# A change to a kernel

A Trainium2 kernel in Tile. Each change is traced through the code before it is run; then its result is given, and at the end why.

## The inputs

From the reference program:

~~~python
D_MODEL = 1024
BATCH = 1
SEQ = 512
DEPTH = 1
DEC_BATCH = 1
DEC_SEQ = 256
PAST_LEN = 128
N_META = 16
NORM_EPS = 1e-6
SSM_WIDTH = D_MODEL // 2
SSM_GROUP = 16
SSM_GROUPS = SSM_WIDTH // SSM_GROUP
SSM_STATE = 64
SSM_DT_MIN = 1e-3
SSM_DT_MAX = 1e-1
RET_HEADS = 4
RET_QK_DIM = 128
RET_V_DIM = 2 * RET_QK_DIM
RET_QK_WIDTH = RET_HEADS * RET_QK_DIM
RET_V_WIDTH = RET_HEADS * RET_V_DIM
RET_CHUNK = 128
ROPE_BASE = 10000.0
D_FF = ((-(-8 * D_MODEL // 3) + 255) // 256) * 256
IN_SPLITS = (SSM_WIDTH, RET_QK_WIDTH, RET_QK_WIDTH, RET_V_WIDTH, RET_V_WIDTH, D_MODEL, D_MODEL)
IN_WIDTH = sum(IN_SPLITS)
IN_SPLIT_POINTS = tuple(sum(IN_SPLITS[:i + 1]) for i in range(len(IN_SPLITS) - 1))
kernel_name = "hybrid_s5_retention_encoder"
_drawn_inputs = setup_inputs
def setup_inputs(seed: int = 0) -> dict:
    key = jax.random.key(seed)
    ks = jax.random.split(key, 24)
    f32 = jnp.float32
    def normal(k, shape):
        return jax.random.normal(k, shape, f32)
    def dense(k, fan_in, fan_out):
        return normal(k, (DEPTH, fan_in, fan_out)) * fan_in ** -0.5
    def gain(k, shape):
        return 1.0 + 0.02 * normal(k, shape)
    ssm_shape = (DEPTH, 2, SSM_GROUPS, SSM_STATE)
    b_shape = (DEPTH, 2, SSM_GROUPS, SSM_STATE, SSM_GROUP)
    c_shape = (DEPTH, 2, SSM_GROUPS, SSM_GROUP, SSM_STATE)
    n_idx = jnp.arange(SSM_STATE, dtype=f32)
    heads = jnp.arange(RET_HEADS, dtype=f32)
    decay_init = jnp.log(2.0 ** (5.0 + heads) - 1.0)
    return {
        "x_prompt": normal(ks[0], (BATCH, SEQ, D_MODEL)),
        "x_sample": normal(ks[1], (DEC_BATCH, DEC_SEQ, D_MODEL)),
        "meta_tokens": 0.5 * normal(ks[2], (N_META, D_MODEL)),
        "norm_mix_g": gain(ks[3], (DEPTH, D_MODEL)),
        "w_in": dense(ks[4], D_MODEL, IN_WIDTH),
        "ssm_lam_re": -0.5 + 0.01 * normal(ks[5], ssm_shape),
        "ssm_lam_im": jnp.pi * n_idx + 0.01 * normal(ks[6], ssm_shape),
        "ssm_log_step": jax.random.uniform(ks[7], (DEPTH, 2, SSM_GROUPS), f32,
                                           math.log(SSM_DT_MIN), math.log(SSM_DT_MAX)),
        "ssm_b_re": normal(ks[8], b_shape) * (2 * SSM_GROUP) ** -0.5,
        "ssm_b_im": normal(ks[9], b_shape) * (2 * SSM_GROUP) ** -0.5,
        "ssm_c_re": 0.5 * normal(ks[10], c_shape),
        "ssm_c_im": 0.5 * normal(ks[11], c_shape),
        "ssm_d": normal(ks[12], (DEPTH, SSM_WIDTH)),
        "w_ssm_glu": dense(ks[13], SSM_WIDTH, 2 * D_MODEL),
        "ret_decay_logit": decay_init + 0.01 * normal(ks[14], (DEPTH, 2, RET_HEADS)),
        "w_ret_out": dense(ks[15], RET_V_WIDTH, D_MODEL),
        "w_out": dense(ks[16], D_MODEL, D_MODEL),
        "norm_ffn_g": gain(ks[17], (DEPTH, D_MODEL)),
        "w_ffn_in": dense(ks[18], D_MODEL, 2 * D_FF),
        "w_ffn_out": dense(ks[19], D_FF, D_MODEL),
        "norm_final_g": gain(ks[20], (D_MODEL,)),
    }
def setup_inputs(seed=0):
    import zlib
    import numpy as np
    out = dict(_drawn_inputs(seed))
    spreads = {}
    factors = {'norm_mix_g': 3.965, 'ssm_lam_re': 8.0, 'norm_ffn_g': 4.087, 'norm_final_g': 2.958}
    for name, (base, spread) in spreads.items():
        noise = np.random.default_rng([zlib.crc32(name.encode()), seed]).standard_normal(out[name].shape)
        drawn = base * np.exp(spread * noise) if base else spread * noise
        out[name] = jnp.asarray(drawn.astype(out[name].dtype))
    for name, factor in factors.items():
        out[name] = (out[name] * factor).astype(out[name].dtype)
    return out
~~~

## The kernel

This version passes the check below. Parts that the changes do not touch are left out, as marked.

~~~python
import math
from collections import deque
import concourse.bass as bass
import concourse.tile as tile
from concourse import mybir
from concourse.masks import make_identity
F32 = mybir.dt.float32
F32R = mybir.dt.float32r
I32 = mybir.dt.int32
AF = mybir.ActivationFunctionType
ALU = mybir.AluOpType
PSUM = bass.MemoryType.PSUM
DRAM = bass.MemoryType.DRAM
D = 1024
NM = 16
SP = 512
SS = 256
NT = SP + SS
NA = NT + NM
KT = D // 128
H = 4
DV = 256
G = 32
DFF = 2816
KF = DFF // 128
EPS = 1e-6
MAGIC = 12582912.0
QSCALE = 128 ** -0.5
SPILL = 10
WR = 3
WH = 6
EARLY = (1, 2)
AH = 6
WARM = 24
NPLAIN = 20
NC = 3
# ... lines 37 to 46 stand in the diff
Y_T = (72, 3.91)
N0 = 11
def build(nc, tc, I, O):
    V = nc.vector
    A = nc.scalar
    P = nc.gpsimd
    T = nc.tensor
    def pool(name, bufs=1, side=None, space=None):
        kw = {}
        if space is not None:
            kw["space"] = space
        if side is not None:
            kw["side"] = side
        if space is not DRAM:
            kw["reuse_waits"] = "tile"
        return tc.tile_pool(name=name, bufs=bufs, **kw)
    def raw(t):
        return t.bitcast(F32)
    def mm3(out, l, r, start, stop):
        T.matmul(out, l[0], r[0], start=start, stop=False)
        T.matmul(out, l[0], r[1], start=False, stop=False)
        T.matmul(out, l[1], r[0], start=False, stop=stop)
    def mm(out, l, r, start=True, stop=True):
        T.matmul(out, l, r, start=start, stop=stop)
    def tt(e, out, a, b, op):
        e.tensor_tensor(out=out, in0=a, in1=b, op=op)
    def ts(e, out, a, s1, op0, s2=None, op1=None):
        if op1 is None:
            e.tensor_scalar(out=out, in0=a, scalar1=s1, scalar2=None, op0=op0)
        else:
            e.tensor_scalar(out=out, in0=a, scalar1=s1, scalar2=s2, op0=op0, op1=op1)
    def stt(out, a, s, b, op0, op1):
        V.scalar_tensor_tensor(out=out, in0=a, scalar=s, in1=b, op0=op0, op1=op1)
    def act(out, a, f, **kw):
        A.activation(out=out, in_=a, func=f, **kw)
    C3, C4 = P, P
    MUL, ADD, SUB = ALU.mult, ALU.add, ALU.subtract
    ctx = []
    def enter(cm):
        p = cm.__enter__()
        ctx.append(cm)
        return p
    def leave(cm):
        ctx.remove(cm)
        cm.__exit__(None, None, None)
    dr = enter(pool("dr", space=DRAM))
    uscr = dr.tile([512, 8, 99], F32, name="uscr")
    yscr = dr.tile([512, 8, 97], F32, name="yscr")
    kdscr = dr.tile([G, 16, 15, 16], F32, name="kdscr")
    fbscr = dr.tile([G // 4, 128, 2, 4, 128], F32, name="fbscr")
    kqscr = dr.tile([2 * H, 128, NA], F32, name="kqscr")
    vscr = dr.tile([H, 128, 6, DV], F32, name="vscr")
    vmscr = dr.tile([H, NM, DV], F32, name="vmscr")
    zscr = dr.tile([H, 128, 6, DV], F32, name="zscr")
    tabscr = dr.tile([H, 128, 6, 256], F32, name="tabscr")
    gascr = dr.tile([KT, 128, NT], F32, name="gascr")
    gbscr = dr.tile([KT, 128, NT], F32, name="gbscr")
    pp_cm = pool("pp", bufs=2, space=PSUM)
    pp = enter(pp_cm)
    p1_cm = pool("p1", bufs=4, space=PSUM)
    p1 = enter(p1_cm)
    def pair():
        return pp.tile([128, 2, 512], F32, name="pair", tag="pair")
    def single():
        return p1.tile([128, 512], F32, name="single", tag="single")
    cp = enter(pool("cp"))
    ident = cp.tile([128, 128], F32, name="ident")
    make_identity(nc, ident)
    mhalf = cp.tile([128, 8], F32, name="mhalf")
    P.memset(mhalf, -0.5)
    zero8 = cp.tile([128, 8], F32, name="zero8")
    P.memset(zero8, 0.0)
    wk = enter(pool("wk"))
    def load(src, p=None):
        if p is None:
            r = wk.tile([128, 1024], F32, name="wraw", tag="wraw", bufs=WR)
        else:
            r = p.tile([128, 1024], F32, name="wrax", tag="wrax")
        nc.sync.dma_start(out=r, in_=src)
        return r
# ... lines 127 to 158 left out
    gp = hp = ha = pb = None
# ... lines 160 to 168 left out
    def weights():
        for i in range(NPLAIN):
            yield from plain(i)
        for i in range(12):
            yield from units.pop(i) if i in units else pair_unit(i)
        for j in range(44, len(srcs)):
            yield from plain(j)
# ... lines 176 to 311 left out
    def s5_params():
# ... lines 313 to 317 left out
        yield from pexp(dt, G)
# ... lines 319 to 321 left out
        def magnitude():
            tt(V, mag, lr, dt, MUL)
            yield
            yield from pexp(mag, G)
        def angle():
# ... lines 327 to 330 left out
            yield from chain(
# ... lines 332 to 356 left out
            yield from together(sine(), cosine())
            for _ in range(2):
                s2, c2t = tmp(), tmp()
                yield from chain(
# ... lines 361 to 365 left out
        def denominator():
            yield from chain(
# ... lines 368 to 371 left out
        yield from together(angle(), magnitude(), denominator())
# ... lines 373 to 391 left out
        def inputs():
            t1, t2, t3, t4, cr, ci, nr = (tmp() for _ in range(7))
            ai = pw[:, 1, 1, :]
            yield from chain(
# ... lines 396 to 416 left out
        yield from together(inputs(), powers())
# ... lines 418 to 602 left out
    def e_lane():
        def transposed(e):
            et = s5.tile([128, 2, BK, 128], F32, name="et", tag="et", bufs=2)
            for ri in range(2):
                ps = single()
                for g in range(BK):
                    T.transpose(ps[:, g * 128:(g + 1) * 128],
                                e[ri][:, g, 1:9].rearrange("p t h -> p (t h)"), ident)
                act(et[:, ri].rearrange("p g c -> p (g c)"), ps, AF.Copy)
            return et
        es = {0: gbank(0, pwE, 0, Bb, False)}
        ets = {}
        yield
        es[1] = gbank(1, pwE, 0, Bb, False)
        ets[0] = transposed(es[0])
        V.memset(X[64:128, :, :, 0:2], 0.0)
        V.memset(X[64:128, :, :, 66:67], 0.0)
        yield
        for b in range(NB):
            if b + 2 < NB:
                es[b + 2] = gbank(b + 2, pwE, 0, Bb, False)
            if b + 1 < NB:
                ets[b + 1] = transposed(es.pop(b + 1))
            yield
            et = ets.pop(b)
            for g2 in range(BK // 2):
                ps = single()
                psv = ps[:, :396].rearrange("p (g r c) -> p r g c", g=2, r=2)
                for gg in range(2):
                    g = g2 * 2 + gg
                    for ri in range(2):
                        mm(psv[:, ri, gg], et[:, ri, g, :], Vt[:, b * BK + g, :])
                gs = slice(b * BK + g2 * 2, b * BK + g2 * 2 + 2)
                act(X[0:64, :, gs, :], psv[0:64], AF.Copy)
                act(X[64:128, :, gs, 2:66], psv[64:128, :, :, 65:1:-1], AF.Copy)
                V.tensor_copy(out=X[64:128, :, gs, 67:99], in_=psv[64:128, :, :, 98:66:-1])
            if b == NB - 3:
                late_params()
            yield
    def scan_lane():
        Xf = X.rearrange("p r g c -> p (r g) c")
        A8f = A8.rearrange("p k r g -> p k (r g)")
        def step(dst, src, nseq, parts):
            pr = s5.tile([128, 2, 2, 64], F32, name="prod", tag="prod", bufs=1)
            pv = pr[:parts, :nseq]
            sh = [parts, nseq, 2, 64]
            def seqs(s0):
                a = Xf[:parts, :, s0:s0 + 65 * (nseq - 1) + 1:65] if nseq > 1 else Xf[:parts, :, s0:s0 + 1]
                return a.rearrange("p x s -> p s x")
            tt(V, pv, seqs(src)[:, :, None, :].to_broadcast(sh),
               A8f[:parts, None].to_broadcast(sh), MUL)
            d = seqs(dst)
            tt(V, d, d, pv[:, :, 0, :], ADD)
            dv = (X[:parts, :, :, dst:dst + 65 * (nseq - 1) + 1:65] if nseq > 1
                  else X[:parts, :, :, dst:dst + 1])
            sw = pv[:, :, 1, :].rearrange("p s (r g) -> p s r g", r=2)[:, :, ::-1, :]
            tt(V, dv.rearrange("p r g s -> p s r g"), dv.rearrange("p r g s -> p s r g"), sw, ADD)
        step(1, 0, 1, 64)
        V.tensor_copy(out=X[0:64, :, :, 66:67], in_=X[0:64, :, :, 1:2])
        yield
        for i in range(63):
            step(2 + i, 1 + i, 2 if i < 31 else 1, 128)
            yield
    tabled = [0]
    def table_lane():
        bms = [s5t.tile([128, 2, BK, 48], F32, name=f"bm{i}") for i in range(2)]
        for bm in bms:
            P.memset(bm, 0.0)
        fs, kss = {}, {}
        for b in range(NB + 2):
            tabled[0] = b - 1
            if b < NB:
                gs = slice(b * BK, (b + 1) * BK)
                fs[b] = gbank(b, pwF, 1, Cc, True)
                bm = bms[b % 2]
                for ri in range(2):
                    act(bm[0:64, ri, :, 0:16], Bb[0:64, ri, gs], AF.Copy)
                    act(bm[64:128, ri, :, 16:32], Bb[64:128, ri, gs], AF.Copy)
                    act(bm[:, ri, :, 32:48], Bb[:, ri, gs], AF.Copy)
            if b > 1:
                gs = slice((b - 2) * BK, (b - 1) * BK)
                ks = kss.pop(b - 2)
                k0 = ks[32:48, :, 0, :]
                tt(V, k0, k0, Dg[32:48, :, gs].rearrange("p h g -> p g h"), ADD)
                kd = kdscr[gs].rearrange("g h l k -> h g l k")
                nc.sync.dma_start(out=kd[:, :, 0:7], in_=ks[16:32, :, 2:9])
                nc.sync.dma_start(out=kd[:, :, 7:8], in_=ks[32:48, :, 0:1])
                nc.sync.dma_start(out=kd[:, :, 8:15], in_=ks[0:16, :, 1:8])
            if 0 < b < NB + 1:
                f, bm = fs.pop(b - 1), bms[(b - 1) % 2]
                for ri in range(2):
                    nc.sync.dma_start(out=fbscr[b - 1, :, ri], in_=f[ri][:, :, 1:9].rearrange("p g t h -> p g (t h)"))
                ks = s5t.tile([48, BK, 9, 16], F32, name="ks", tag="ks", bufs=2)
                for g2 in range(BK // 2):
                    ps = single()
                    psv = ps[:48, :288].rearrange("p (g c) -> p g c", g=2)
                    for gg in range(2):
                        g = g2 * 2 + gg
                        for ri in range(2):
                            mm(psv[:, gg], bm[:, ri, g, :],
                               f[ri][:, g].rearrange("p t h -> p (t h)"), ri == 0, ri == 1)
                    act(ks[:, g2 * 2:g2 * 2 + 2].rearrange("p g j h -> p g (j h)"), psv, AF.Copy)
                kss[b - 1] = ks
            yield
    GK = 2 * math.sqrt(2 / math.pi)
    def y_lane():
        def tables(b):
            while tabled[0] <= b:
                next(lanes["s"])
# ... lines 712 to 734 left out
        for _ in lanes["r"]:
# ... lines 736 to 748 left out
                    mm(psv[:, g], fb[:, 0, g, :], sy[:, 0, g, :], False, False)
                    mm(psv[:, g], fb[:, 1, g, :], sy[:, 1, g, :], False, True)
                pss[b] = psv
                if b + 2 < NB:
                    fbs[b + 2] = load_f(b + 2)
                if b % 2 and b // 2 + 2 < NB // 2:
                    tgs[b // 2 + 2] = load_t(b // 2 + 2)
            if b > 0:
                c = b - 1
                psv = pss.pop(c)
                if c % 2 == 0:
                    yss[c // 2] = s5.tile([128, 2 * BK, 97], F32, name="ys", tag="ys", bufs=2)
                ys = yss[c // 2]
                t1 = s5.tile([128, BK, 97], F32, name="gt1", tag="tm", bufs=1)
                act(t1, psv, AF.Square)
                ts(V, t1, t1, 0.044715 * GK, MUL, GK, ADD)
                tt(V, t1, psv, t1, MUL)
                act(t1, t1, AF.Sigmoid)
                tt(V, ys[:, c % 2 * BK:(c % 2 + 1) * BK], psv, t1, MUL)
                if c % 2:
                    yv = yscr[64 * c - 64:64 * c + 64].rearrange("(g h) t c -> t h g c", h=16)
                    for t in range(8):
                        nc.sync.dma_start(out=yv[t], in_=ys[16 * t:16 * t + 16])
            yield
    def decay_params():
        e, nx = tmp(8), tmp(8)
        ts(V, nx, dlg, -1.0, MUL)
        yield
        tt(V, e, nx, dlg, ALU.min)
        yield
        yield from pexp(e, 8)
        z, zz, s, l = tmp(8), tmp(8), tmp(8), tmp(8)
        ts(V, z, e, 2.0, ADD)
        yield
        V.reciprocal(out=z, in_=z)
        yield
        tt(V, z, z, e, MUL)
        yield
        tt(V, zz, z, z, MUL)
        yield
        ts(V, s, zz, 1.0 / 17, MUL)
        yield
        for c in (15, 13, 11, 9, 7, 5, 3):
            stt(s, s, 1.0 / c, zz, ADD, MUL)
            yield
        ts(V, l, dlg, 0.0, ALU.min)
        yield
        stt(s, s, 1.0, z, ADD, MUL)
        yield
        stt(lgc, s, -2.0, l, MUL, ADD)
        yield
        lf, lb = lgc[:, 0:4], lgc[:, 4:8]
        for j, (src, c) in enumerate(((lf, 1.0), (lf, -1.0), (lf, 255.0), (lb, 1.0), (lb, -1.0), (lb, 256.0))):
            ts(V, dcols[:, j, :], src, c, MUL)
            yield
        act(carry, lf, AF.Exp, scale=256.0)
        act(wm, lf[:16], AF.Exp, scale=midx[:, 0:1])
    def ret_tables():
        def rt(tag):
            return s5.tile([128, 2, 256], F32, name="rt", tag=tag, bufs=2)
        for h in range(H):
            def dc(j):
                return dcols[:, j, h:h + 1]
            wq, wk_ = rt("ys"), rt("ys")
            act(wq[:, 0], jrow, AF.Exp, scale=dc(0), bias=dc(0))
            act(wq[:, 1], jrow, AF.Exp, scale=dc(4), bias=dc(5))
            yield
            act(wk_[:, 0], jrow, AF.Exp, scale=dc(1), bias=dc(2))
            act(wk_[:, 1], jrow, AF.Exp, scale=dc(3))
            nc.sync.dma_start(out=tabscr[h][:, 2:4], in_=wq)
            yield
            nc.sync.dma_start(out=tabscr[h][:, 4:6], in_=wk_)
            yield
            dm, dt_ = rt("tg"), rt("tg")
            ts(V, dm, rel, 0.0, ALU.max, dc(0), MUL)
            yield
            ts(V, dt_, rel, 0.0, ALU.min, dc(4), MUL)
            tt(V, dm, dm, dt_, ADD)
            yield
            act(dm, dm, AF.Exp)
# ... lines 829 to 837 stand in the diff
        return [x[:, KH[r], TH[c]] for x in n1]
    B11, B21, T1, T2, B22, T3, T4 = range(7)
    nops = {B11: quarter(0, 0), B21: quarter(1, 0), B22: quarter(1, 1), T1: quarter(0, 1)}
    def rsum(out, op, c, eng):
        hi, lo = (raw(x[:, c]) for x in nops[op])
        tt(eng, out, hi, lo, ADD)
    def n1_split(op, c, x, eng=V):
        hi, lo = nops[op]
        act(hi[:, c], x, AF.Copy)
        tt(eng, lo[:, c], x, raw(hi[:, c]), SUB)
    def sums_lane():
        for c in range(4):
            b11, b12, b22 = (tc_.tile([128, 384], F32, name=n, tag=n) for n in ("b11", "b12", "b22"))
            rsum(b12, T1, c, P)
            rsum(b22, B22, c, P)
            tt(P, b22, b22, b12, SUB)
            rsum(b11, B11, c, P)
            yield
            n1_split(T3, c, b22)
            tt(P, b11, b11, b22, ADD)
            hi, lo = (raw(x[:, c]) for x in nops[B21])
            tt(P, b12, hi, b11, SUB)
            tt(P, b12, b12, lo, ADD)
            yield
            n1_split(T2, c, b11)
            n1_split(T4, c, b12)
            yield
    dlg = s5.tile([128, 8], F32, name="dlg")
    midx = s5.tile([16, 1], F32, name="midx")
# ... lines 867 to 878 stand in the diff
        while events and events[0][0] <= clock[0] + 0.01:
            run_event(events.popleft()[1])
    cms = {}
    def run_event(name):
        nonlocal tn1, tc_
        if name == "free":
            for n in "es":
                for _ in lanes[n]:
                    pass
            leave(st_cm)
            leave(sp_cm)
            cms["tn"] = pool("tn1", side="right")
            tn1 = enter(cms["tn"])
            for op in (T4, T3, T2):
                nops[op] = [tn1.tile([128, 4, 384], F32R, name=f"n1t{op}{x}") for x in ("hi", "lo")]
            cms["tc"] = pool("tc", side="right")
            tc_ = enter(cms["tc"])
            lanes["c"] = sums_lane()
        else:
            next(lanes[name], None)
    tn1 = tc_ = None
    def bank():
        return pb.tile([128, 512], F32, name="bank", tag="bank")
    def small(name, bufs=1):
        return gp.tile([128, 384], F32, name=name, tag=name, bufs=bufs)
    def gate_pair(i, done):
        def prod(op):
            w = ws.next()
            ps = bank()[:, :384]
            for k in range(4):
                mm3(ps, [x[:, k * 128:(k + 1) * 128] for x in w], [x[:, k, :] for x in nops[op]], k == 0, k == 3)
            return ps
        q1, u1, u2 = small("q1"), small("u1"), small("u2")
        act(q1, prod(B11), AF.Copy)
        yield
        c11 = small("c", NC)
        tt(V, c11, prod(B21), q1, ADD)
        done(i, 0, 0, c11)
        yield
        tt(V, u1, prod(T2), q1, ADD)
        yield
        c12 = small("c", NC)
        tt(V, c12, prod(B22), u1, ADD)
        yield
        tt(V, u2, prod(T3), u1, ADD)
        yield
        c21 = small("c", NC)
        tt(V, c21, prod(T4), u2, ADD)
        done(i, 1, 0, c21)
        yield
        c22 = small("c", NC)
        p5 = prod(T1)
        tt(V, c12, p5, c12, ADD)
        done(i, 0, 1, c12)
        tt(V, c22, p5, u2, ADD)
        done(i, 1, 1, c22)
        yield
    def gate_done(i, r, c, x):
        act(x, x, AF.Sigmoid)
        nc.sync.dma_start(out=(gbscr if r else gascr)[i][:, TH[c]], in_=x)
    def gate_pairs():
        for i in range(KT):
            yield from gate_pair(i, gate_done)
    st = [dict() for _ in range(H)]
    def hilo(name, shape, src, eng=V, p=None):
        p = p or hp
        hi = p.tile(shape, F32R, name=name + "hi", tag=name + "hi")
        lo = p.tile(shape, F32R, name=name + "lo", tag=name + "lo")
        act(hi, src, AF.Copy)
        tt(eng, lo, src, raw(hi), SUB)
        return hi, lo
    def tab(h, name, j, bufs=1, p=None):
        t = (p or hp).tile([128, 2, 256], F32, name=name, tag=name, bufs=bufs)
        nc.sync.dma_start(out=t, in_=tabscr[h][:, 2 * j:2 * j + 2])
        return t
    def rotated(i, n):
        x = (hp if i % 2 else ha).tile([128, NA], F32, name="kr", tag="qr" if i % 2 else "kr", bufs=1 + i % 2)
        s = ha.tile([128, NA], F32, name="sw", tag="sw", bufs=1)
        nc.sync.dma_start(out=x[:, :n], in_=kqscr[i][:, :n])
        nc.sync.dma_start(out=s[0:64, :n], in_=kqscr[i][64:128, :n])
# ... lines 959 to 1005 left out
        return ha.tile([128, 2, DV], F32, name="vr", tag="vr", bufs=2)
# ... lines 1007 to 1094 left out
    t1s = {}
    def t1_sum(c, eng):
        x = small(("q1", "u1", "u2")[c]) if c < 3 else hp.tile([128, 512], F32, name="sr", tag="sr", bufs=1)[:, :384]
        b1 = hp.tile([128, 2, DV], F32, name="zo", tag="zo", bufs=1).rearrange("p a b -> p (a b)")[:, :384]
        rsum(x, T1, c, eng)
        rsum(b1, B11, c, eng)
        tt(eng, x, x, b1, SUB)
        t1s[c] = x
# ... lines 1103 to 1111 left out
        gp = enter(cms["gp"])
        cms["ha"] = pool("ha", side="right")
        ha = enter(cms["ha"])
# ... lines 1115 to 1152 left out
            n = 384 + meta * b
            for kh in range(2):
                for k in range(4 * kh, 4 * kh + 4):
                    mm3(ps[:, b, :n], wsl(w, k * 128, 128), [x[:, k, 384 * b:384 * b + n] for x in n1],
                        k == 0, k == KT - 1)
                if kh == 0:
                    yield HALF / 2
            act(s[:, 384 * b:384 * b + n], ps[:, b, :n], AF.Copy, scale=QSCALE if i % 2 else 1.0)
            yield HALF / 2
        nc.sync.dma_start(out=kqscr[i][:, :NT + meta], in_=s[:, :NT + meta])
    def v_unit(h):
        ws.ahead = 2
        w = []
        for g in ((0, 1), (2, 3), (4, 5, 6)):
            pr = pair()
            ps = [pr[:, 0, :DV], pr[:, 1, :DV]] + ([single()[:NM, :DV]] if len(g) > 2 else [])
            for kh in range(2):
                if len(w) < 4:
                    w += ws.two()
                for p, j in zip(ps, g):
                    for k in range(4 * kh, 4 * kh + 4):
                        mm3(p, [x[:, k, 128 * j:128 * j + rows[j]] for x in n1], wsl(w, k * 256, 256),
                            k == 0, k == KT - 1)
                    yield HALF / 3
            s = stage()
            act(s[:, :512].rearrange("p (j c) -> p j c", j=2), pr[:, :, :DV], AF.Copy)
            nc.sync.dma_start(out=vscr[h][:, g[0]:g[0] + 2], in_=s[:, :512].rearrange("p (j c) -> p j c", j=2))
            if len(g) > 2:
                s = stage()
                act(s[:NM, :DV], ps[2], AF.Copy)
                nc.sync.dma_start(out=vmscr[h], in_=s[:NM, :DV])
    def v_last(h):
        w = []
        pre = b_steps()
        for g in ((0, 1), (2, 3), (4, 5, 6)):
            ps = [bank() for _ in g]
            for kh in range(2):
                if len(w) < 4:
                    w += ws.two()
                for p, j in zip(ps, g):
                    for k in range(4 * kh, 4 * kh + 4):
                        mm3(p[:rows[j], :DV], [x[:, k, 128 * j:128 * j + rows[j]] for x in n1],
                            wsl(w, k * 256, 256), k == 0, k == KT - 1)
                    next(pre, None)
            for p, j in zip(ps, g):
                s = small("c", NC)[:rows[j], :DV]
                act(s, p[:rows[j], :DV], AF.Copy)
                nc.sync.dma_start(out=vscr[h][:, j] if j < 6 else vmscr[h], in_=s)
        for _ in pre:
            pass
    def plain_units():
        for i in range(2 * H):
            yield from kq_unit(i)
        for h in range(H - 1):
            yield from v_unit(h)
    next(lanes["e"])
    u_block(0, 1)
    u_out(0)
    uws[3] = ws.two()
    u_block(1, 1)
    u_out(1)
    u_block(2, 1)
    u_out(2)
    u_block(3, 0)
    next(lanes["e"])
    u_block(3, 1)
    fetch(6)
    u_out(3)
    nc.sync.dma_start(out=dlg, in_=I["dlg"].to_broadcast([128, 8]))
    nc.sync.dma_start(out=midx, in_=I["midx"])
    nc.sync.dma_start(out=rel, in_=I["rel"])
    nc.sync.dma_start(out=jrow, in_=I["jrow"])
    ws.ahead = WH - 2
    passed(0)
    for t in plain_units():
        passed(t)
    passed(1000)
    for g in lanes.values():
        for _ in g:
            pass
# ... lines 1233 to 1240 stand in the diff
                mm3(ps[:, b, :384], wsl(w, k * 128, 128),
                    [x[:, k, b * 384:(b + 1) * 384] for x in zT], k == 0, k == KT - 1)
    def z_load(h):
        if h < H:
            z = g2.tile([128, 6, DV], F32, name="z", tag="z", bufs=2)
            nc.sync.dma_start(out=z, in_=zscr[h])
            zs[h] = z
    zs = {}
    for h in range(H):
        slots = [
            lambda: (k_split(h), vm_split(h)),
            lambda: (z_out(h - 1, 0) if h else 0, v_split(h, 0)),
            lambda: (k_states(h), q_decay(h)),
            lambda: (v_split(h, 1), None),
            lambda: (k_load(h + 1), v_split(h, 2)),
            lambda: (scores(h, 2), None),
            lambda: (vm_load(h + 1), v_load(h + 1, 0)),
            lambda: (states(h), k_turn(h + 1)),
            lambda: (k_rope(h + 1), None),
            lambda: (outs(h, 2), scores(h, 1), q_load(h + 1)),
            lambda: (z_out(h, 2), None),
            lambda: (outs(h, 1), scores(h, 0), q_turn(h + 1)),
            lambda: (z_out(h, 1), dm_load(h + 1), q_rope(h + 1)),
            lambda: (outs(h, 0), q_split(h + 1)),
# ... lines 1265 to 1270 stand in the diff
                g2 = enter(g2_cm)
                z_load(0)
                z_load(1)
            if i not in SKIP[h]:
                f()
    z_out(H - 1, 0)
    f(100)
    leave(cms["hp"])
    zt_cm = pool("ztp")
    ztp = enter(zt_cm)
    zT = [ztp.tile([128, KT, NT], F32R, name=f"zT{s}") for s in ("hi", "lo")]
    def z_features(h, r, c, sg):
        ps = bank()[:, :384]
        for i in range(3):
            T.transpose(ps[:, i * 128:i * 128 + 128], zs[h][:, 3 * c + i, r * 128:(r + 1) * 128], ident)
        x = g2.tile([128, 384], F32, name="zx", tag="zx", bufs=2)
        tt(V, x, ps, sg, MUL)
        hi, lo = (t[:, 2 * h + r, TH[c]] for t in zT)
        act(hi, x, AF.Copy)
        tt(P, lo, x, raw(hi), SUB)
    todo = deque()
    def g_done(h, r, c, x):
        s = g2.tile([128, 384], F32, name="gs", tag="gs", bufs=2)
        act(s, x, AF.Sigmoid)
        tt(P, x, x, s, MUL)
        todo.append([0, lambda: z_features(h, r, c, x)])
    for h in range(H):
        if h:
            z_load(h + 1)
        for _ in gate_pair(h, g_done):
            for t in todo:
                t[0] += 1
            if todo and todo[0][0] > 2:
                todo.popleft()[1]()
    leave(cms["pb"])
    pp_cm = pool("pp", bufs=2, space=PSUM)
    pp = enter(pp_cm)
    p1_cm = pool("p1", bufs=4, space=PSUM)
    p1 = enter(p1_cm)
    def bank():
        return single()
    rps = []
    for m in range(2):
        w = ws.two()
        ps = pair()
        ret_out(ps, w, range(6))
        rps.append((ps, w))
        while todo:
            todo.popleft()[1]()
    man.__exit__(None, None, None)
    leave(g2_cm)
    leave(cms["gp"])
    leave(cms["tn"])
    leave(n1p_cm)
    wx_cm = pool("wx", side="right")
    wx = enter(wx_cm)
    we_cm = pool("we", side="right")
    we = enter(we_cm)
    mx_cms = [pool(n, side="right") for n in ("mxp2", "mxp1")]
    mxps = [enter(c) for c in mx_cms]
    mx2 = [mxps[0].tile([128, KT, 384], F32R, name=f"mx2{s}") for s in ("hi", "lo")]
    mx1 = [mxps[1].tile([128, KT, 384], F32R, name=f"mx1{s}") for s in ("hi", "lo")]
    gl_cm = pool("glp")
    glp = enter(gl_cm)
    yT = [glp.tile([128, 4, NT], F32R, name=f"yT{s}") for s in ("hi", "lo")]
    for m in range(4):
        yr = wx.tile([128, 8, 97], F32, name="yr", tag="nx2", bufs=2)
        nc.sync.dma_start(out=yr, in_=yscr[128 * m:128 * m + 128])
        for lo_, hi_, c0 in ((0, SP, 0), (SP, NT, 65)):
            n = (hi_ - lo_) // 8
            oh = yT[0][:, m, lo_:hi_].rearrange("p (c t) -> p t c", t=8)
            ol = yT[1][:, m, lo_:hi_].rearrange("p (c t) -> p t c", t=8)
            act(oh, yr[:, :, c0:c0 + n], AF.Copy)
            tt(V, ol, yr[:, :, c0:c0 + n], raw(oh), SUB)
    sgbs = []
    def ret_evac(m):
        ps, w = rps[m]
        sgb = glp.tile([128, 2, 384], F32, name="sgb", tag="sgb", bufs=3)
        nc.sync.dma_start(out=sgb, in_=gbscr[m].rearrange("p (b c) -> p b c", b=2))
        tt(V, sgb, ps[:, :, :384], sgb, MUL)
# ... lines 1351 to 1387 left out
    B11, B21, T1, T2, B22, T3, T4 = range(7)
# ... lines 1389 to 1439 left out
    def weights_b():
        for kp in range(4):
            yield from whole(I["wo"][0, kp])
        for kp in range(2):
            yield from whole(I["wo"][1, kp])
        for kp in range(2, 4):
            yield from whole(I["wo"][1, kp], p=we, bufs=4, tag="e")
        for m in EARLY:
            yield from ffn_early(m)
        for m in range(KF):
            yield from ffn_unit(m)
# ... lines 1451 to 1490 left out
    def rows_second(ps, j, nx, mid):
        b1 = keep[j]
        h21, l21 = (raw(x) for x in at(B21, j))
        hi = {op: at(op, j)[0] for op in (T1, T2, B22, T3, T4)}
        lo = {op: at(op, j)[1] for op in (T1, T2, B22, T3, T4)}
# ... lines 1496 to 1500 left out
        act(hi[T1], x1, AF.Copy)
# ... lines 1502 to 1506 left out
        low(V, T1, x1)
# ... lines 1508 to 1579 left out
    def small(name, bufs=1):
# ... lines 1581 to 1583 left out
        q1, c11 = small("q1", 3), small("c11", 3)
# ... lines 1585 to 1600 left out
    def gated(m, get, fr):
# ... lines 1602 to 1612 left out
        act(q5, get(T1), AF.Copy)
# ... lines 1614 to 1883 left out
def kernel(**inputs):
    import concourse.bacc as _bacc
    from concourse.bass_utils import run_bass_kernel_spmd as _run
# ... lines 1887 to 1897 left out
~~~

## The check

Each version is built for the chip and then run in the instruction-level simulator with its race detector on. The run must end, and the outputs must be finite and agree with the reference within bounds. A version can fail by a data race, a semaphore race, a deadlock, NaN or inf, wrong values, a read of memory that it has not written, or a refusal by the build. The simulator fills memory that was never written with NaN and refuses most reads of bytes that still belong to an earlier tile. Tile gives a tile its slot at its first write; tiles of one tag take their slots in the order in which the code first writes them, while other ready work may be reordered; a deadlock over slots is found when the kernel is built.

## Change 1, to the kernel above

~~~diff
--- before.py
+++ after.py
@@ -37,10 +37,12 @@
 VLP = (0, 1, 2)
 SKIP = ((), (), (), ())
 Z_SLOT = 9
+T1_AT = (0, 1, 3, 4)
 HALF = 3.84
 E_T = (0, 0.5)
 R_T = (12, 0.8)
-D_T = (10, 0.652)
+D_T = (10, 0.6)
+X_T = (38, 1.5)
 S_T = (8, 6.0)
 T_FREE = 72
 C_DT = 3.308
@@ -829,9 +831,6 @@
             yield
             nc.sync.dma_start(out=tabscr[h][:, 0:2], in_=dm)
             yield
-    def decay_lane():
-        yield from decay_params()
-        yield from ret_tables()
     KH = [slice(0, 4), slice(4, 8)]
     TH = [slice(0, 384), slice(384, 768)]
     def quarter(r, c):
@@ -867,12 +866,12 @@
     rel = s5.tile([128, 2, 256], F32, name="rel")
     jrow = s5.tile([128, 256], F32, name="jrow")
     tp.append(s5)
-    lanes = {"e": e_lane(), "r": scan_lane(), "s": table_lane(), "y": y_lane(), "d": decay_lane()}
+    lanes = {"e": e_lane(), "r": scan_lane(), "s": table_lane(), "y": y_lane(), "d": decay_params(), "x": ret_tables()}
     clock = [0.0]
     def spread(name, t0, dt, n):
         return [(t0 + dt * i, name) for i in range(n)]
     events = deque(sorted(
-        spread("e", *E_T, 16) + spread("r", *R_T, 64) + spread("s", *S_T, 10) + spread("d", *D_T, 90)
+        spread("e", *E_T, 16) + spread("r", *R_T, 64) + spread("s", *S_T, 10) + spread("d", *D_T, 45) + spread("x", *X_T, 24)
         + [(T_FREE, "free")] + spread("c", T_FREE + 0.1, C_DT, 12) + spread("y", *Y_T, 12), key=lambda e: e[0]))
     def passed(t):
         clock[0] += t
@@ -1233,8 +1232,6 @@
     b_start()
     v_last(H - 1)
     ws.ahead = 4
-    for c in range(4):
-        n1_split(T1, c, t1s[c])
     def ret_out(ps, w, ks):
         for b in range(2):
             for k in ks:
@@ -1265,6 +1262,9 @@
         ]
         for i, s in enumerate(slots):
             s()
+            if h == 0 and i in T1_AT:
+                c = T1_AT.index(i)
+                n1_split(T1, c, t1s[c])
             if h == H - 1 and i == Z_SLOT:
                 leave(cms["ha"])
                 g2_cm = pool("g2", side="right")
~~~

### Trace

1. The diff, in order.
 - Constants: `T1_AT = (0, 1, 3, 4)` is new, the step of `D_T` goes from 0.652 to 0.6, and `X_T = (38, 1.5)` is new.
 - `decay_lane` is removed. It joined `decay_params` (writes `lgc`, `dcols`, `carry`, `wm`) to `ret_tables` (reads `dcols`, `rel`, `jrow`; tags `ys` and `tg`, two slots each; writes `tabscr`).
 - Lane "d" becomes `decay_params()`, and lane "x" is `ret_tables()`.
 - The 90 "d" events become 45 "d" and 24 "x".
 - Four `n1_split(T1, c, t1s[c])` calls leave the place after `v_last(H - 1)`.
 - They reappear in the head loop at h = 0, after `s()` and before `f()`. They touch `nops[T1]` (a quarter of `n1`) and the tiles tagged `q1`, `u1`, `u2`, `sr`.

2. Does "x" start before "d" has written `dcols`? The "d" events lie at 10 + 0.6·i, the last at 36.4; the first "x" is at 38. Because events are sorted by time, all 45 "d" calls are traced first.

3. Are 45 calls enough? The printed yields of `decay_params` are 2 before `pexp`, then z, reciprocal, z·e, zz and s (5), the loop over c (7), l, s and lgc (3), and dcols (6). That is 23, plus those of `pexp(e, 8)`. The last `dcols` column is written at call 23 + n, so n must be at most 22. The body of `pexp` is left out. An exponential by range reduction and a polynomial, one instruction per yield, would fit in 22, but the line that decides is not printed. `carry` and `wm` come one call later. Even if missed there, the drain `for g in lanes.values()` runs "d" before "x", ahead of the head loop. This stays a residual doubt.

4. Are 24 "x" calls enough? Each head has yields after wq, after wk_ with the DMA of wq, after the second DMA, after the first `ts`, after the `tt`, after the Exp, and after the last DMA. That is 7 per head and 28 in all. Call 22 is head 3's wq (69.5), call 23 its wk_ (71), and call 24 the DMA of wk_ (72.5). Calls 25 to 28 are left for the final drain, whose dictionary order is e, r, s, y, d, x. So `tabscr[3][:, 0:2]` is written late but before the phase that loads it, and Tile orders the DRAM write and read through the tile.

5. Do tags `ys` and `tg` tangle with `y_lane`, which starts at 72? Head 2's `tg` tiles get their last access at call 21 (68). At 72 no `tg` tile of "x" is open; head 3 takes `tg` only after "y" is exhausted, when each of its tiles has had its last reader. For `ys`, wq and wk_ are both first written by 71. The first `ys` tile of `y_lane` appears in its `b > 0` trip, a later call. It needs wq's slot, freed by a DMA traced at 71, and the next needs wk_'s slot, freed by the DMA traced at 72.5. Those DMAs are traced before any `ys` tile of "y", so no cycle forms.

6. Does "free" at 72 remove storage that "x" still uses? It leaves `st_cm` and `sp_cm`. The working tiles, `rel` and `jrow` come from `s5`, which later `y_lane` trips use as well. Which pool holds `dcols` is in a left-out line. The "x" calls after 72 would read dc(0) and dc(4), so the printed lines neither close nor establish this.

7. The moved splits. At i = 0 the order is slot work, split c = 0 (reads the `q1` tile), `f()`. The body of `f` is left out, but 4 heads × 14 slots = 56 and 8 gate pairs × 7 yields = 56, so one yield per call fits with `SKIP` empty. Call 1 writes the new `q1`, after the old one was read at i = 0.

8. Trips 1 to 3. At i = 1 split c = 1 reads the old `u1`; `f()` runs the B21 product and does not touch `u1`. At i = 2 there is no split; `f()` writes the new `u1` from T2. The old one was read a slot earlier. At i = 3 split c = 2 reads the old `u2`; `f()` does B22 into `c12`, tag `c`.

9. Trips 4 to 6. At i = 4 split c = 3 reads the `sr` tile; `f()` then writes the new `u2`, whose old tile was read at i = 3. At i = 5 the T4 product runs. At i = 6 `p5 = prod(T1)` reads all four k columns of `nops[T1]`, complete since i = 4. Thus no T1 product sees unsplit n1 data. The next T1 product, seven calls later, reads the same operand.

10. Is the n1 quarter that T1 overwrites needed by anyone between the old and new places? The old code had already overwritten it before the loop, so no reader in the loop relied on the original values. `v_last` is traced earlier and its reads precede the writes by Tile's dependencies. B11, B21 and B22 are other quarters. `t1_sum` reads T1 raw in the `t1s` stage, before any split.

11. Could `sr`, one slot of `hp`, be taken again in slots 0 to 4? The tile is 512 fp32 wide, the size of two 256-wide blocks, which suggests `scores(h, 2)` at i = 5, after the read at i = 4. Its definition is left out. An earlier reuse would wait for the split's two instructions, which need only the sum and the T1 tile; whether they could move ahead depends on the unseen `man` context. The other scratch, tag `zo`, has its last read inside `t1_sum`.

12. Engines and operands: `n1_split` issues a ScalarE Copy to F32R and a VectorE subtract, SBUF to SBUF, unchanged in shape. The Trainium skill ("VectorE: DVE Perf Modes") says a same-engine read after write needs a semaphore; Tile emits these, and the sum, split and product remain tracked tile accesses. No new storage is added.

13. Weighing: the riskiest new access is `prod(T1)` at i = 6 after splits spread over slots 0 to 4, closed by `T1_AT` ending at 4 together with the 56-for-56 count; next come the old `u1` and `u2`, read one slot before their replacements. The call budget of `pexp`, the pool of `dcols` and the reuse of `sr` rest on unseen lines. No printed line leads to a failure, so the forecast is a pass with moderate doubt.

Verdict before the run: it passes the check (chance of passing: 77 in 100).

### Result

The version passed the check.

## Why change 1 passed

A near version deadlocked:

~~~text
DeadlockException: Deadlock detected!
Tile q1_3575 (needed by I-3607, InstActivation from kernel.py::83) is waiting for a slot of tag 'q1' (without tag= or offset=, a tile's tag is its name) of pool 'gp' (bufs=1); all of that tag's slots are held by q1_3331.
Tile vr_3612 (needed by I-3613, InstDMACopy from kernel.py::1013) is waiting for a slot of tag 'vr' (without tag= or offset=, a tile's tag is its name) of pool 'ha' (bufs=2); all of that tag's slots are held by vr_3412, vr_3573.
If the tiles on a line above must be live at the same time, raise bufs= for their tag or give some of them another tag.
  line 1894, in kernel: with tile.TileContext(nc) as tc:
~~~

From that version to this one:

~~~diff
--- before.py
+++ after.py
@@ -38,5 +38,5 @@
 SKIP = ((), (), (), ())
 Z_SLOT = 9
-T1_AT = (1, 2, 3, 4)
+T1_AT = (0, 1, 3, 4)
 HALF = 3.84
 E_T = (0, 0.5)
~~~

The tightest point is tag `q1` of pool `gp`, which has one slot because `small(name, bufs=1)` gives it one. `t1_sum` puts `t1s[0]` in a `q1` tile, whose last reader is `n1_split(T1, 0, t1s[0])`. The first `f()` of the head loop runs `gate_pair` to its first yield, and there `act(q1, prod(B11), AF.Copy)` writes the next `q1` tile.

With `T1_AT` starting at 0, the split stands before `f()` at i = 0, so the old tile's last read precedes the new tile's first write. The rule comes from the message and from the stated slot rule: a tile takes its slot at its first write, and the holder must have been released.

The near version started at 1, so split 0 came after that write. Its message fits: `q1_3575`, needed by an InstActivation, waits for the slot held by `q1_3331`. Likely the split's own ScalarE copy stood behind that activation, so the slot was never freed. The `vr` line is likely a follow-on, since the reader that would free a slot stands behind the same blockage.

The other tiles keep their order in both versions. `u1` is rewritten at i = 2 and `u2` at i = 4; here they are read at i = 1 and 3, in the near version at i = 2 and 3, each before `f()`.

On a chip. No chip run of this version is shown, and a pass in the simulator leaves that open.

The trace in hindsight. The forecast was right. Step 7 decided it: the split at i = 0 reads the `q1` tile before `f()` writes the next one. Steps 8 and 9 place `u1`, `u2` and `sr` correctly. Step 13 ranks `prod(T1)` above the tighter `q1` reuse, but step 7 had closed that.

The sums recount: 23 + n calls, 28 table calls, 68, 69.5, 71 and 72.5, and 56 against 56.

Steps 3, 6, 7 and 11 rested partly on left-out lines: `pexp`, the pool of `dcols`, the body of `f`, and the definition of `scores`. The pass shows that none of these breaks the build or the simulated run; it does not give the length of `pexp`.

To carry over. When the last read of a scratch tile in a one-slot tag moves into a loop that also advances a generator, find the generator step that first writes the next tile of that tag, and check that the moved read is traced before it, down to the order within one trip.
